# Stick-breaking attention values: the high and low pieces of V share one stationary operand, and two engines join the two halves of the result

A Trainium2 kernel in raw Bass, reviewed for correctness before it was run.

## The reference

~~~python
import math
import jax, jax.numpy as jnp
from jax import lax
import numpy as np
D_MODEL = 1024
BATCH = 1
SEQ = 1024
DEPTH = 1
MEM_LEN = 256
SB_HEADS = 8
SB_HEAD_DIM = D_MODEL // 16
SB_WIDTH = SB_HEADS * SB_HEAD_DIM
SB_BLOCK = 128
RET_HEADS = 4
RET_QK_DIM = D_MODEL // 8
RET_V_DIM = 2 * RET_QK_DIM
RET_QK_WIDTH = RET_HEADS * RET_QK_DIM
RET_V_WIDTH = RET_HEADS * RET_V_DIM
RET_CHUNK = 128
ROPE_BASE = 10000.0
N_BRANCHES = 2
OFF_SB_Q = 0
OFF_SB_K = OFF_SB_Q + SB_WIDTH
OFF_SB_V = OFF_SB_K + SB_WIDTH
OFF_RET_Q = OFF_SB_V + SB_WIDTH
OFF_RET_K = OFF_RET_Q + RET_QK_WIDTH
OFF_RET_V = OFF_RET_K + RET_QK_WIDTH
OFF_RET_G = OFF_RET_V + RET_V_WIDTH
OFF_GATE = OFF_RET_G + RET_V_WIDTH
IN_WIDTH = OFF_GATE + N_BRANCHES * D_MODEL
MEM_HEADS = 4
MEM_HEAD_DIM = D_MODEL // MEM_HEADS
FFN_HIDDEN = -(-8 * D_MODEL // (3 * 256)) * 256
DN_ALPHA = (2.0 * DEPTH) ** 0.25
DN_BETA = (8.0 * DEPTH) ** -0.25
LN_EPS = 1e-5
kernel_name = "hybrid_stickbreak_retention_deepnorm"
def layer_norm(x, g, b):
    xf = x.astype(jnp.float32)
    mu = jnp.mean(xf, -1, keepdims=True)
    var = jnp.mean(jnp.square(xf - mu), -1, keepdims=True)
    return ((xf - mu) * lax.rsqrt(var + LN_EPS)).astype(x.dtype) * g + b
def head_norm(x):
    xf = x.astype(jnp.float32)
    mu = jnp.mean(xf, -1, keepdims=True)
    var = jnp.mean(jnp.square(xf - mu), -1, keepdims=True)
    return (xf - mu) * lax.rsqrt(var + LN_EPS)
def rotary(x):
    S, d = x.shape[1], x.shape[-1]
    half = d // 2
    inv = 1.0 / (ROPE_BASE ** (jnp.arange(half, dtype=jnp.float32) / half))
    ang = jnp.arange(S, dtype=jnp.float32)[:, None] * inv[None, :]
    cos = jnp.cos(ang)[None, :, None, :]
    sin = jnp.sin(ang)[None, :, None, :]
    xf = x.astype(jnp.float32)
    x1, x2 = xf[..., :half], xf[..., half:]
    return jnp.concatenate([x1 * cos - x2 * sin, x1 * sin + x2 * cos], -1).astype(x.dtype)
def stick_breaking_attention(q, k, v):
    B, S, H, d = q.shape
    nb = S // SB_BLOCK
    qb = (q.astype(jnp.float32) * (d ** -0.5)).reshape(B, nb, SB_BLOCK, H, d).transpose(1, 0, 3, 2, 4)
    kf = k.astype(jnp.float32).transpose(0, 2, 1, 3)
    vf = v.astype(jnp.float32).transpose(0, 2, 1, 3)
    key_pos = jnp.arange(S)
    def one_block(args):
        q_blk, blk = args
        q_pos = blk * SB_BLOCK + jnp.arange(SB_BLOCK)
        mask = key_pos[None, :] < q_pos[:, None]
        z = jnp.einsum('bhqd,bhkd->bhqk', q_blk, kf)
        log_beta = jax.nn.log_sigmoid(z)
        log_rem = jnp.where(mask, jax.nn.log_sigmoid(-z), 0.0)
        later = lax.cumsum(log_rem, axis=3, reverse=True) - log_rem
        w = jnp.where(mask, jnp.exp(log_beta + later), 0.0)
        return jnp.einsum('bhqk,bhkd->bhqd', w, vf)
    out = lax.map(one_block, (qb, jnp.arange(nb)))
    return out.transpose(1, 0, 3, 2, 4).reshape(B, S, H * d)
def retention(q, k, v):
    B, S, H, dk = q.shape
    dv = v.shape[-1]
    nc = S // RET_CHUNK
    log_gamma = jnp.log1p(-jnp.exp2(-5.0 - jnp.arange(H, dtype=jnp.float32)))
    qc = (q.astype(jnp.float32) * (dk ** -0.5)).reshape(B, nc, RET_CHUNK, H, dk)
    kc = k.astype(jnp.float32).reshape(B, nc, RET_CHUNK, H, dk)
    vc = v.astype(jnp.float32).reshape(B, nc, RET_CHUNK, H, dv)
    idx = jnp.arange(RET_CHUNK, dtype=jnp.float32)
    rel = idx[:, None] - idx[None, :]
    decay = jnp.where(rel[None] >= 0,
                      jnp.exp(log_gamma[:, None, None] * jnp.maximum(rel, 0.0)[None]), 0.0)
    scores = jnp.einsum('bnihd,bnjhd->bnhij', qc, kc) * decay
    inner = jnp.einsum('bnhij,bnjhe->bnihe', scores, vc)
    k_decay = jnp.exp(log_gamma[None, :] * (RET_CHUNK - 1.0 - idx)[:, None])
    chunk_kv = jnp.einsum('bnjhd,jh,bnjhe->nbhde', kc, k_decay, vc)
    chunk_decay = jnp.exp(log_gamma * RET_CHUNK)[None, :, None, None]
    def step(state, kv):
        return state * chunk_decay + kv, state
    _, states = lax.scan(step, jnp.zeros((B, H, dk, dv), jnp.float32), chunk_kv)
    q_decay = jnp.exp(log_gamma[None, :] * (idx + 1.0)[:, None])
    cross = jnp.einsum('bnihd,ih,nbhde->bnihe', qc, q_decay, states)
    return (inner + cross).reshape(B, S, H, dv)
def memory_cross_attention(x, mem, w_q, w_kv, w_o):
    B, S, _ = x.shape
    q = (x @ w_q).reshape(B, S, MEM_HEADS, MEM_HEAD_DIM)
    kv = (mem @ w_kv).reshape(B, MEM_LEN, 2, MEM_HEADS, MEM_HEAD_DIM)
    k, v = kv[:, :, 0], kv[:, :, 1]
    s = jnp.einsum('bshd,bmhd->bhsm', q.astype(jnp.float32), k.astype(jnp.float32)) * (MEM_HEAD_DIM ** -0.5)
    p = jax.nn.softmax(s, axis=-1)
    o = jnp.einsum('bhsm,bmhd->bshd', p, v.astype(jnp.float32)).reshape(B, S, D_MODEL)
    return o.astype(x.dtype) @ w_o
def setup_inputs(seed: int = 0) -> dict:
    key = jax.random.key(seed)
    ks = jax.random.split(key, 24)
    nrm = lambda k, shape: jax.random.normal(k, shape, jnp.float32)
    def dense(k, fan_in, fan_out, scale=1.0):
        return nrm(k, (DEPTH, fan_in, fan_out)) * (fan_in ** -0.5) * scale
    gain = lambda k: 1.0 + 0.02 * nrm(k, (DEPTH, D_MODEL))
    bias = lambda k, n: 0.02 * nrm(k, (DEPTH, n))
    col_scale = jnp.concatenate([
        jnp.ones((OFF_SB_V,), jnp.float32),
        jnp.full((SB_WIDTH,), DN_BETA, jnp.float32),
        jnp.ones((2 * RET_QK_WIDTH,), jnp.float32),
        jnp.full((RET_V_WIDTH,), DN_BETA, jnp.float32),
        jnp.ones((RET_V_WIDTH + N_BRANCHES * D_MODEL,), jnp.float32)])
    mem_kv_scale = jnp.concatenate([jnp.ones((D_MODEL,), jnp.float32),
                                    jnp.full((D_MODEL,), DN_BETA, jnp.float32)])
    return {
        "x": nrm(ks[0], (BATCH, SEQ, D_MODEL)),
        "mem": nrm(ks[1], (BATCH, MEM_LEN, D_MODEL)),
        "w_in": dense(ks[2], D_MODEL, IN_WIDTH) * col_scale,
        "b_gate": bias(ks[3], N_BRANCHES * D_MODEL),
        "w_sb_o": dense(ks[4], SB_WIDTH, D_MODEL),
        "w_ret_o": dense(ks[5], RET_V_WIDTH, D_MODEL),
        "w_mix_o": dense(ks[6], D_MODEL, D_MODEL, DN_BETA),
        "ln1_g": gain(ks[7]),
        "ln1_b": bias(ks[8], D_MODEL),
        "w_mem_q": dense(ks[9], D_MODEL, D_MODEL),
        "w_mem_kv": dense(ks[10], D_MODEL, 2 * D_MODEL) * mem_kv_scale,
        "w_mem_o": dense(ks[11], D_MODEL, D_MODEL, DN_BETA),
        "ln2_g": gain(ks[12]),
        "ln2_b": bias(ks[13], D_MODEL),
        "w_ffn_in": dense(ks[14], D_MODEL, 2 * FFN_HIDDEN, DN_BETA),
        "w_ffn_out": dense(ks[15], FFN_HIDDEN, D_MODEL, DN_BETA),
        "ln3_g": gain(ks[16]),
        "ln3_b": bias(ks[17], D_MODEL),
    }
def reference(x, mem, w_in, b_gate, w_sb_o, w_ret_o, w_mix_o, ln1_g, ln1_b,
              w_mem_q, w_mem_kv, w_mem_o, ln2_g, ln2_b, w_ffn_in, w_ffn_out, ln3_g, ln3_b):
    B, S, _ = x.shape
    for l in range(DEPTH):
        h = x @ w_in[l]
        sb_q = h[..., OFF_SB_Q:OFF_SB_K].reshape(B, S, SB_HEADS, SB_HEAD_DIM)
        sb_k = h[..., OFF_SB_K:OFF_SB_V].reshape(B, S, SB_HEADS, SB_HEAD_DIM)
        sb_v = h[..., OFF_SB_V:OFF_RET_Q].reshape(B, S, SB_HEADS, SB_HEAD_DIM)
        r_q = rotary(h[..., OFF_RET_Q:OFF_RET_K].reshape(B, S, RET_HEADS, RET_QK_DIM))
        r_k = rotary(h[..., OFF_RET_K:OFF_RET_V].reshape(B, S, RET_HEADS, RET_QK_DIM))
        r_v = h[..., OFF_RET_V:OFF_RET_G].reshape(B, S, RET_HEADS, RET_V_DIM)
        r_g = h[..., OFF_RET_G:OFF_GATE]
        gates = jax.nn.sigmoid(h[..., OFF_GATE:] + b_gate[l]).reshape(B, S, N_BRANCHES, D_MODEL)
        y_sb = stick_breaking_attention(sb_q, sb_k, sb_v).astype(x.dtype) @ w_sb_o[l]
        ret = head_norm(retention(r_q, r_k, r_v)).reshape(B, S, RET_V_WIDTH)
        y_ret = (jax.nn.silu(r_g) * ret.astype(x.dtype)) @ w_ret_o[l]
        mix = (gates[:, :, 0] * y_sb + gates[:, :, 1] * y_ret) @ w_mix_o[l]
        x = layer_norm(DN_ALPHA * x + mix, ln1_g[l], ln1_b[l])
        xa = memory_cross_attention(x, mem, w_mem_q[l], w_mem_kv[l], w_mem_o[l])
        x = layer_norm(DN_ALPHA * x + xa, ln2_g[l], ln2_b[l])
        f = x @ w_ffn_in[l]
        ff = (jax.nn.silu(f[..., :FFN_HIDDEN]) * f[..., FFN_HIDDEN:]) @ w_ffn_out[l]
        x = layer_norm(DN_ALPHA * x + ff, ln3_g[l], ln3_b[l])
    return x
_drawn_inputs = setup_inputs
def setup_inputs(seed=0):
    import zlib
    import numpy as np
    out = dict(_drawn_inputs(seed))
    spreads = {}
    factors = {'b_gate': 38.346,
     'ln1_g': 7.769,
     'ln1_b': 8.092,
     'ln2_g': 7.929,
     'ln2_b': 7.542,
     'ln3_g': 8.162,
     'ln3_b': 8.212}
    for name, (base, spread) in spreads.items():
        noise = np.random.default_rng([zlib.crc32(name.encode()), seed]).standard_normal(out[name].shape)
        drawn = base * np.exp(spread * noise) if base else spread * noise
        out[name] = __import__('jax').numpy.asarray(drawn.astype(out[name].dtype))
    for name, factor in factors.items():
        out[name] = (out[name] * factor).astype(out[name].dtype)
    return out
~~~

## The kernel before

This version passed the check below.

Parts that the change does not touch are left out, as marked.

~~~python
from contextlib import ExitStack
import numpy as np
import concourse.bass as bass
from concourse import mybir
ALU = mybir.AluOpType
ACT = mybir.ActivationFunctionType
F32 = mybir.dt.float32
F32R = mybir.dt.float32r
AX_X = mybir.AxisListType.X
P = 128
D = 1024
SEQ = 1024
HALF = 512
KT = D // P
MEM = 256
SB_HEADS, SB_DIM = 8, 64
SB_PAIRS = SB_HEADS // 2
SB_WIDTH = SB_HEADS * SB_DIM
RET_HEADS, RET_QK, RET_V = 4, 128, 256
RET_WIDTH = RET_HEADS * RET_V
MEM_HEADS, MEM_DIM = 4, 256
FFN = 2816
FFN_TILES = FFN // P
ALPHA = 2.0 ** 0.25
EPS = 1e-5
QT = SEQ // P
MASKED = -1e30
BLK_SB_Q, BLK_SB_K, BLK_SB_V = 0, 4, 8
BLK_RET_Q, BLK_RET_K, BLK_RET_V, BLK_RET_G = 12, 16, 20, 28
BLK_GATE_SB, BLK_GATE_RET = 36, 44
CH_RET, CH_GRET, CH_SB, CH_GSB, CH_MIX, CH_MEM, CH_MO, CH_FFN = 0, 24, 40, 55, 64, 80, 104, 120
SRC_MIX, SRC_MEM, SRC_MO, SRC_FFN = 64, 72, 96, 104
U_RET, U_GRET, U_SB, U_GSB, U_MIX, U_MEM, U_MO, U_FFN = 0, 40, 56, 60, 74, 90, 114, 130
RU, XU = 10, 6
QUART = KT // 2
A11, A12, S2, S1, S3, A22, S4, A21 = range(8)
PLAIN_FORMS = (A11, A21, A12, A22)
PLAIN = 2
FORM_LIST = [(p, i) for p in range(PLAIN) for i in PLAIN_FORMS] + [
    (p, i) for p in range(PLAIN, FFN_TILES) for i in range(7)]
FORMS = len(FORM_LIST)
FORM_AT = {form: f for f, form in enumerate(FORM_LIST)}
PLAIN_PRODUCTS = 8 * PLAIN
PRODUCTS = PLAIN_PRODUCTS + 7 * (FFN_TILES - PLAIN)
SUMS = (S1, S2, S3, S4)
RING = 4
ADDS = KT - 1
TILES_BESIDE = {10: (0,), 11: (1, 2), 12: (3,), 13: (4, 5), 14: (6,), 15: (7,)}
TURN_ORDER = (2, 3, 0, 1)
QUARTER = 256
SLOTS, TURNS = 6, 3
FIRST_OUTS = 6
LAST_TILES = [range(k, min(k + 4, FFN_TILES)) for k in range(0, FFN_TILES, 4)]
ITEMS = 2 * FFN_TILES + len(LAST_TILES)
SECTIONS = ((0, 512), (512, 256), (768, 256))
TAIL_DVE = 5
TAIL_ORDER = (0, 1, 5, 2, 6, 3, 7, 4)
STEPS = SB_PAIRS * QT
EARLY = 3
def f32(ap):
    return ap.bitcast(F32)
def half(hf):
    return slice(hf * HALF, (hf + 1) * HALF)
def layer_program(nc, xT, memT, stream8, params, rope, consts, ret_branch, mid_x, hidden_store, outT):
    ctx = ExitStack()
    with ctx:
        def sem(name):
            return ctx.enter_context(nc.semaphore(name))
        def sb(stack, name, shape, dt=F32):
            return stack.enter_context(nc.sbuf_tensor(name, shape, dt))
        with ExitStack() as st:
            far_hi, far_lo = sb(st, "far_hi", [P, 16, HALF], F32R), sb(st, "far_lo", [P, 16, HALF], F32R)
        x_hi = sb(ctx, "x_hi", [P, KT, SEQ], F32R)
        x_lo = sb(ctx, "x_lo", [P, KT, SEQ], F32R)
        sq_hi, sq_lo, sk_hi, sk_lo, sv_hi, sv_lo, beta = [], [], [], [], [], [], []
        def stick_set(stack, j):
            for to, name in ((sq_hi, "sq_hi"), (sq_lo, "sq_lo"), (sk_hi, "sk_hi"), (sk_lo, "sk_lo")):
                to.append(sb(stack, f"{name}{j}", [P, SEQ], F32R))
            for to, name in ((sv_hi, "sv_hi"), (sv_lo, "sv_lo")):
                to.append(sb(stack, f"{name}{j}", [P, QT, P], F32R))
            beta.append(sb(stack, f"beta{j}", [P, 2, SEQ]))
        with ExitStack() as st:
            stick_set(st, 1)
        with ExitStack() as st:
            held = sb(st, "held", [P, 4, HALF])
            gated = sb(st, "gated", [P, SEQ])
            hidden = sb(st, "hidden", [P, 2, SEQ])
            sb(st, "gap0", [P, D])
            w_early = sb(st, "w_early", [P, 2, D], F32R)
        with ExitStack() as st:
            y_acc = sb(st, "y_acc", [P, KT, HALF])
            y_total, y_total_sq, y_mean2, y_rstd = (
                sb(st, n, [P, HALF]) for n in ("y_total", "y_total_sq", "y_mean2", "y_rstd"))
        acc = sb(ctx, "acc", [P, KT, SEQ])
        w_raw = sb(ctx, "w_raw", [P, 2, D])
        w_hi = [sb(ctx, f"w_hi{s}", [P, D], F32R) for s in range(2)]
        w_lo = [sb(ctx, f"w_lo{s}", [P, D], F32R) for s in range(2)]
        par = sb(ctx, "par", [P, 64])
# ... lines 99 to 104 left out
        with ExitStack() as st:
            rq_hi, rq_lo = sb(st, "rq_hi", [P, SEQ], F32R), sb(st, "rq_lo", [P, SEQ], F32R)
            rk_hi, rk_lo = sb(st, "rk_hi", [P, SEQ], F32R), sb(st, "rk_lo", [P, SEQ], F32R)
            rv_hi, rv_lo = sb(st, "rv_hi", [P, QT, RET_V], F32R), sb(st, "rv_lo", [P, QT, RET_V], F32R)
            tmp_a, tmp_b = sb(st, "tmp_a", [P, SEQ]), sb(st, "tmp_b", [P, SEQ])
            with ExitStack() as s2:
# ... lines 111 to 114 left out
            ret_out = sb(st, "ret_out", [P, 2, HALF])
            rt_sum, rt_sq = sb(st, "rt_sum", [P, HALF]), sb(st, "rt_sq", [P, HALF])
            rt_sum_hi, rt_sum_lo, rt_sq_hi, rt_sq_lo = (
                sb(st, n, [P, HALF], F32R) for n in ("rt_sum_hi", "rt_sum_lo", "rt_sq_hi", "rt_sq_lo"))
            r_mean2, r_rstd = sb(st, "r_mean2", [P, HALF]), sb(st, "r_rstd", [P, HALF])
            silu_g = sb(st, "silu_g", [P, 2, SEQ])
            diag = sb(st, "diag", [P, P])
            ret_ones = sb(st, "ret_ones", [P, P], F32R)
        with ExitStack() as st:
            ret_hi, ret_lo = sb(st, "ret_hi", [P, KT, SEQ], F32R), sb(st, "ret_lo", [P, KT, SEQ], F32R)
            gate_ret = sb(st, "gate_ret", [P, 2, SEQ])
        with ExitStack() as st:
            sb_out = sb(st, "sb_out", [P, 4, SEQ])
            with ExitStack() as s2:
                stick_set(s2, 0)
                stick = sb(s2, "stick", [P, 2, SEQ + 1])
                wT_hi, wT_lo = sb(s2, "wT_hi", [P, 2, SEQ], F32R), sb(s2, "wT_lo", [P, 2, SEQ], F32R)
                vT = sb(s2, "vT", [P, SEQ])
            for pieces in (sq_hi, sq_lo, sk_hi, sk_lo, sv_hi, sv_lo, beta):
                pieces.reverse()
            gate_sb = sb(st, "gate_sb", [P, EARLY, SEQ])
            with ExitStack() as s2:
                sb(s2, "gap1", [P, SEQ])
                sbo_hi, sbo_lo = sb(s2, "sbo_hi", [P, 4, SEQ], F32R), sb(s2, "sbo_lo", [P, 4, SEQ], F32R)
                gate_late = sb(s2, "gate_late", [P, KT - EARLY, SEQ])
        with ExitStack() as st:
            a_hi, a_lo = [], []
            for hf in range(2):
                a_hi.append(sb(st, f"a_hi{hf}", [P, KT, HALF], F32R))
                a_lo.append(sb(st, f"a_lo{hf}", [P, KT, HALF], F32R))
            square = sb(st, "square", [P, 2, HALF])
            sb(st, "gap4", [P, 2, HALF])
            total_hi, total_lo, total_sq_hi, total_sq_lo = (
                sb(st, n, [P, HALF], F32R) for n in ("total_hi", "total_lo", "total_sq_hi", "total_sq_lo"))
            ln_mean2, ln_var = sb(st, "ln_mean2", [P, HALF]), sb(st, "ln_var", [P, HALF])
        with ExitStack() as st:
            t_hi, t_lo = {}, {}
# ... lines 152 to 191 left out
        unit = ctx.enter_context(nc.psum_tensor("unit", [P, 2, SEQ], F32))
        aux = ctx.enter_context(nc.psum_tensor("aux", [P, 4, HALF], F32))
# ... lines 194 to 199 left out
        x_hi_done, x_split = sem("x_hi_done"), sem("x_split")
        unit_ready = sem("unit_ready")
        unit_drained = [sem(f"unit_drained{s}") for s in range(2)]
        rope_loaded, rope_products, rotated, rot_hi, rot_split = (
            sem(n) for n in ("rope_loaded", "rope_products", "rotated", "rot_hi", "rot_split"))
        rv_hi_done = sem("rv_hi_done")
        rz_ready, rp_hi_done, diag_masked, diag_hi, diag_lo, rp_split = (
            sem(n) for n in ("rz_ready", "rp_hi_done", "diag_masked", "diag_hi", "diag_lo", "rp_split"))
        ret_copied, rt_added, rt_hi, rt_split, norm_ready = (
            sem(n) for n in ("ret_copied", "rt_added", "rt_hi", "rt_split", "norm_ready"))
        r_mean_sq, r_var, r_std, r_rstd_ready, ret_centered, ret_normed, ret_gated = (
            sem(n) for n in ("r_mean_sq", "r_var", "r_std", "r_rstd_ready", "ret_centered", "ret_normed", "ret_gated"))
        ret_hi_done, ret_split = sem("ret_hi_done"), sem("ret_split")
        stick_edge, fill_ready, fill_drained = sem("stick_edge"), sem("fill_ready"), sem("fill_drained")
        qk_hi, fill_hi, v_turned, sv_hi_done, sv_split, z_ready, z_masked, z_read, stick_scanned = (
            sem(n) for n in ("qk_hi", "fill_hi", "v_turned", "sv_hi_done", "sv_split", "z_ready", "z_masked", "z_read",
                             "stick_scanned"))
        acc_saved, acc_back = sem("acc_saved"), sem("acc_back")
        w_ready, wt_ready, wt_hi, wt_split, sbo_ready, sbo_stored = (
            sem(n) for n in ("w_ready", "wt_ready", "wt_hi", "wt_split", "sbo_ready", "sbo_stored"))
        sbo_hi_done, sbo_split, branch_summed = sem("sbo_hi_done"), sem("sbo_split"), sem("branch_summed")
        mem_loaded, mem_hi_done, mem_split = sem("mem_loaded"), sem("mem_hi_done"), sem("mem_split")
        mkq_hi, s_ready, least_ready, exp_done, inv_ready, prob_ready = (
            sem(n) for n in ("mkq_hi", "s_ready", "least_ready", "exp_done", "inv_ready", "prob_ready"))
        turn_ready, turn_hi, turn_split = sem("turn_ready"), sem("turn_hi"), sem("turn_split")
        t_ready, t_hi_done, t_split_pool, t_split_dve, form_summed = (
            sem(n) for n in ("t_ready", "t_hi_done", "t_split_pool", "t_split_dve", "form_summed"))
        p1_held, u2_held, p5_held, u3_held, c11_done, c22_done, c21_done, c12_done = (
            sem(n) for n in ("p1_held", "u2_held", "p5_held", "u3_held", "c11_done", "c22_done", "c21_done", "c12_done"))
        mid_stored = [sem(f"mid_stored{j}") for j in range(2)]
        gate_ready, hidden_ready = sem("gate_ready"), sem("hidden_ready")
        hidden_stored = [sem(f"hidden_stored{j}") for j in range(2)]
        o_loaded, h_loaded = [sem(f"o_loaded{j}") for j in range(2)], x_loaded[1:1 + TURNS]
        pool_tiles = sem("pool_tiles")
        h_hi_done, h_split, tile_done = (sem(n) for n in ("h_hi_done", "h_split", "tile_done"))
        out_stored = (sem("out_stored"), *x_loaded[1 + TURNS:3 + TURNS])
        y_reloaded = (x_loaded[0], x_loaded[3 + TURNS])
        class Norm:
# ... lines 238 to 316 left out
        def section(s):
            c0, n = SECTIONS[s]
            return slice(c0 % HALF, c0 % HALF + n)
        def stat_bank(s, j):
            return out_bank((6, 2, 4)[s] + j)[:, 0:SECTIONS[s][1]]
# ... lines 322 to 407 left out
        def _(pool):
# ... lines 409 to 480 left out
            for g in range(STEPS):
                n = (g % QT + 1) * P
                for hd in range(2):
                    pool.wait_ge(stick_scanned, 2 * g + hd + 1)
                    pool.tensor_tensor(beta[g % 2][:, hd, 0:n], beta[g % 2][:, hd, 0:n],
                                       stick[:, hd, SEQ - n + 1:SEQ + 1], ALU.mult).then_inc(w_ready, 1)
                    if g in FILL_SPLITS:
                        (single_lo if hd else single_hi)(FILL_SPLITS[g])
# ... lines 489 to 526 left out
        def _(pe):
# ... lines 528 to 570 left out
            with pe.Fori(0, RET_HEADS) as h:
# ... lines 572 to 602 left out
                def state_values():
                    u = free_unit(U_RET, RU, h, 8)
                    pe.wait_ge(rp_split, h * 10 + 4)
                    for e in range(2):
                        w = slice(e * P, (e + 1) * P)
                        triple(u[:, e * HALF:(e + 1) * HALF], state_hi[:, w], state_lo[:, w], rq_hi[:, HALF:SEQ],
                               rq_lo[:, HALF:SEQ], True, False)
# ... lines 610 to 615 left out
                def values(t):
# ... lines 617 to 621 left out
                    for e in range(2):
                        c0 = e * HALF + q0 - hf * HALF
                        x = triple(u[:, c0:c0 + n], rv_hi[:, kb, e * P:(e + 1) * P], rv_lo[:, kb, e * P:(e + 1) * P],
                                   rp_hi[:, t % 2, 0:n], rp_lo[:, t % 2, 0:n], kb == 0, kb == last_kb)
                    if kb == last_kb:
# ... lines 627 to 667 left out
            def logits(g):
                p, qt = divmod(g, QT)
                q, n = slice(qt * P, (qt + 1) * P), (qt + 1) * P
                if g == 0:
                    pe.wait_ge(unit_drained[0], U_SB // 2 + 2)
# ... lines 673 to 676 left out
                if p and qt == 0:
                    pe.wait_ge(fill_hi, 4 * p)
                a_hi, a_lo, b_hi, b_lo = sq_hi[p % 2], sq_lo[p % 2], sk_hi[p % 2], sk_lo[p % 2]
                for c0 in range(0, n, HALF):
                    c1 = min(n, c0 + HALF)
                    for l, r, start, stop in ((a_hi, b_hi, True, False), (a_hi, b_lo, False, False),
                                              (a_lo, b_hi, False, True)):
                        if p and qt == 0 and r is b_lo:
                            pe.wait_ge(fill_drained, 6 * p - 2)
                        for hd in range(2):
                            rows = slice(hd * SB_DIM, (hd + 1) * SB_DIM)
                            x = pe.matmul(unit[:, hd, c0:c1], l[rows, q], r[rows, c0:c1], start=start, stop=stop,
                                          skip_group_check=True)
                            if stop and c1 == n:
                                x.then_inc(z_ready, 1)
            def turn_w(g, hd):
                pe.wait_ge(w_ready, 2 * g + hd + 1)
                pe.wait_ge(wt_split, 2 * g + hd)
                for b in range(g % QT + 1):
                    x = pe.transpose(aux[:, b // 4, b % 4 * P:(b % 4 + 1) * P], beta[g % 2][:, hd, b * P:(b + 1) * P],
                                     ident[:])
                x.then_inc(wt_ready, 1)
            def turn_v_half(p, part):
                if part:
# ... lines 701 to 703 left out
                for b in range(4):
                    x = pe.transpose(unit[:, 1, HALF + b * P:HALF + (b + 1) * P],
                                     vT[:, (4 * part + b) * P:(4 * part + b + 1) * P], ident[:])
                x.then_inc(v_turned if p or part == 0 else unit_ready, 1)
            def values_split(p, part):
                if p or part == 0:
                    pe.wait_ge(sv_split, v_count(p, part))
                else:
                    pe.wait_ge(unit_drained[1], U_SB // 2 + 2)
            def sb_values(g, hd):
                p, qt = divmod(g, QT)
                pe.wait_ge(wt_hi, 2 * g + hd + 1)
                if hd == 0:
                    if qt in (0, 4):
                        values_split(p, qt // 4)
                    if g and qt % 2 == 0:
                        pe.wait_ge(sbo_stored, g)
                c0 = hd * 2 * P + qt % 2 * P
                out = aux[0:SB_DIM, 2, c0:c0 + P]
                v = slice(hd * SB_DIM, (hd + 1) * SB_DIM)
                for b in range(qt + 1):
                    keys = slice(b * P, (b + 1) * P)
                    pe.matmul(out, sv_hi[p % 2][:, b, v], wT_hi[:, hd, keys], start=b == 0, stop=False,
                              skip_group_check=True)
                    pe.matmul(out, sv_lo[p % 2][:, b, v], wT_hi[:, hd, keys], start=False, stop=False,
                              skip_group_check=True)
                pe.wait_ge(wt_split, 2 * g + hd + 1)
                for b in range(qt + 1):
                    keys = slice(b * P, (b + 1) * P)
                    x = pe.matmul(out, sv_hi[p % 2][:, b, v], wT_lo[:, hd, keys], start=False, stop=b == qt,
                                  skip_group_check=True)
                if qt % 2 and hd:
                    x.then_inc(sbo_ready, 1)
            def fill(use, ks):
                kind, c, hf = fill_use(use)
                s = c % 2
                for k in ks:
                    wk = slice(k * P, (k + 1) * P)
                    if k == 0:
                        pe.wait_ge(fill_drained, use)
                        if hf == 0:
                            pe.wait_ge(w_split, c + 1)
                    x = pe.matmul(aux[:, 3, :], w_hi[s][:, wk], x_lo[:, k, half(hf)], start=(k == 0), stop=False,
                                  skip_group_check=True)
                    if k == 0 and hf == 0:
                        x.then_inc(chunk_started, 1)
                    pe.matmul(aux[:, 3, :], w_hi[s][:, wk], x_hi[:, k, half(hf)], start=False, stop=False,
                              skip_group_check=True)
                    x = pe.matmul(aux[:, 3, :], w_lo[s][:, wk], x_hi[:, k, half(hf)], start=False, stop=(k == KT - 1),
# ... lines 753 to 758 left out
            for g in range(STEPS + 1):
                p, qt = divmod(g, QT)
                if g:
                    turn_w(g - 1, 0)
# ... lines 763 to 799 left out
            def residual(m, chunk, first):
                def tiles(q, ks, **how):
                    hf = q // KT
                    return project(chunk + q, q % 2, [(residual_bank(q), slice(0, HALF))], a_hi[hf], a_lo[hf], ks=ks,
                                   arrived=None if q % KT > 1 else (m.a_hi, m.a_split), before=hf * KT, **how)
                for q in range(2):
# ... lines 806 to 815 left out
            def mem_chunk(h, c, u, j, begins=True):
                return project(h * 6 + (CH_MEM + c), c % 2, [(u[:, j * HALF:j * HALF + MEM], slice(0, MEM))],
                               mem_hi, mem_lo, begins=begins)
            def mem_queries(h, c, u):
# ... lines 820 to 828 left out
            def mem_head(h, more):
                base = U_MEM + 4
                def scores(hf, ends_chunk=False):
                    for dt in range(2):
                        pe.wait_ge(mkq_hi, h * 3 + (2 + dt))
                        for part, (q_part, k_part) in enumerate(((mq_hi, mk_hi), (mq_hi, mk_lo), (mq_lo, mk_hi))):
                            if part == 2:
                                pe.wait_ge(unit_drained[dt], h * 3 + (U_MEM // 2 + 2))
                            for tt in range(4):
                                tok = slice((hf * 4 + tt) * P, (hf * 4 + tt + 1) * P)
                                x = pe.matmul(aux[:, 2 * hf + tt // 2, tt % 2 * MEM:(tt % 2 + 1) * MEM],
                                              q_part[:, dt, tok], k_part[:, dt, :], start=dt == part == 0 and tt % 2 == 0,
# ... lines 841 to 1080 left out
        def _(act):
# ... lines 1082 to 1168 left out
            act.wait_ge(unit_ready, U_SB + 1)
            act.activation(sq_hi[0][:], unit[:, 0, :], ACT.Copy, scale=SB_DIM ** -0.5).then_inc(qk_hi, 1)
            act.wait_ge(unit_ready, U_SB + 2)
            act.activation(sk_hi[0][:], unit[:, 1, :], ACT.Copy).then_inc(qk_hi, 1)
            act.wait_ge(unit_ready, U_SB + 3)
            act.activation(vT[:], unit[:, 0, :], ACT.Copy).then_inc(unit_drained[0], 1)
            def read_z(g, hd):
                n = (g % QT + 1) * P
                act.wait_ge(z_masked, 2 * g + hd + 1)
                act.activation(beta[g % 2][:, hd, 0:n], unit[:, hd, 0:n], ACT.Sigmoid)
                act.activation(stick[:, hd, SEQ - n:SEQ], unit[:, hd, 0:n], ACT.Sigmoid, scale=-1.0).then_inc(z_read, 1)
            def split_w(g, hd):
                n = (g % QT + 1) * P
                act.wait_ge(wt_ready, 2 * g + hd + 1)
                act.activation(wT_hi[:, hd, 0:n], aux[:, 0:2, :].rearrange("p b t -> p (b t)")[:, 0:n], ACT.Copy
                               ).then_inc(wt_hi, 1)
            def drain_fill(use):
                kind, c, hf = fill_use(use)
# ... lines 1187 to 1194 left out
                elif kind == "k":
                    act.activation(sk_hi[(use // 6 + 1) % 2][:, half(hf)], aux[:, 3, :], ACT.Copy).then_inc(fill_hi, 1)
                else:
                    act.activation(sq_hi[(use // 6 + 1) % 2][:, half(hf)], aux[:, 3, :], ACT.Copy, scale=SB_DIM ** -0.5
                                   ).then_inc(fill_hi, 1)
            act.wait_ge(acc_saved, 16 * KT)
            for g in range(STEPS + 1):
                p, qt = divmod(g, QT)
                if g:
                    split_w(g - 1, 0)
                if g < STEPS:
                    read_z(g, 0)
                if g:
                    split_w(g - 1, 1)
                if g < STEPS:
                    read_z(g, 1)
                    if qt < 2:
                        if p or qt == 0:
                            act.wait_ge(v_turned, v_count(p, qt))
                        else:
                            act.wait_ge(unit_ready, U_SB + 4)
                        act.activation(sv_hi[p % 2][:, 4 * qt:4 * qt + 4, :],
                                       unit[:, 1, half(1)].rearrange("p (t d) -> p t d", d=P), ACT.Copy
                                       ).then_inc(sv_hi_done, 1)
                    if g in FILL_ENDS:
                        drain_fill(FILL_ENDS[g])
                if g and g % 2 == 0:
                    pair, two = (g - 1) // QT, (g - 1) % QT // 2
                    act.wait_ge(sbo_ready, g // 2)
                    for hd in range(2):
                        act.activation(sb_out[hd * SB_DIM:(hd + 1) * SB_DIM, pair, two * 2 * P:(two + 1) * 2 * P],
                                       aux[0:SB_DIM, 2, hd * 2 * P:(hd + 1) * 2 * P], ACT.Copy).then_inc(sbo_stored, 1)
            act.wait_ge(sbo_stored, 8 * SB_PAIRS)
            for n in range(KT):
                act.dma_start(acc[:, n, :], ret_branch[n]).then_inc(acc_back, 16)
            for k in range(4):
                act.wait_ge(sbo_stored, 8 * SB_PAIRS)
                act.activation(sbo_hi[:, k, :], sb_out[:, k, :], ACT.Copy).then_inc(sbo_hi_done, 1)
            for j in range(4):
                n = EARLY + j
                act.wait_ge(unit_ready, U_GSB + j + 1)
                act.activation(gate_late[:, j, :], unit[:, j % 2, :], ACT.Sigmoid, bias=par[:, 48 + n:49 + n]
                               ).then_inc(unit_drained[j % 2], 1)
            for hf in range(2):
                act.wait_ge(unit_ready, U_GSB + 5 + hf)
                act.activation(gate_late[:, 4, half(hf)], unit[:, hf, half(hf)], ACT.Sigmoid, bias=par[:, 55:56]
                               ).then_inc(unit_drained[hf], 1)
            def split_a(m, hf, k):
                act.activation(a_hi[hf][:, k, :], acc[:, k, half(hf)], ACT.Copy).then_inc(m.a_hi, 1)
            def single_hi(c):
# ... lines 1245 to 1304 left out
            def mem_unit(s):
                return unit[:, s, :].rearrange("p (a t) -> p a t", a=2)[:, :, 0:MEM]
            def keys(h, k):
                act.wait_ge(unit_ready, h * XU + k)
                act.activation(mk_hi[:], mem_unit(0), ACT.Copy, scale=-MEM_DIM ** -0.5).then_inc(mkq_hi, 1)
# ... lines 1310 to 1589 left out
        def _(dve):
# ... lines 1591 to 1598 left out
            with dve.Fori(0, RET_HEADS) as h:
                def ready(k):
                    dve.wait_ge(unit_ready, h * RU + (U_RET + k + 1))
                for w in range(2):
# ... lines 1603 to 1613 left out
                    dve.wait_ge(unit_drained[w], h * 5 + 1)
                    dve.tensor_tensor(tmp_a[:], tmp_a[:], tmp_b[:], ALU.add).then_inc(rotated, 1)
                    dve.wait_ge(rot_hi, h * 2 + (w + 1))
                    dve.tensor_tensor((rq_lo, rk_lo)[w][:], tmp_a[:], f32((rq_hi, rk_hi)[w][:]), ALU.subtract
# ... lines 1618 to 1622 left out
                def add_blocks(hf):
                    dve.wait_ge(ret_copied, h * 2 + (hf + 1))
                    dve.wait_ge(rt_split, h * 2 + hf)
                    dve.tensor_tensor(rt_sum[:], head_out(hf)[:, 0, :], head_out(hf)[:, 1, :], ALU.add).then_inc(rt_added, 1)
                    dve.wait_ge(unit_drained[(7 + hf) % 2], h * 5 + (4 + hf))
                    dve.tensor_tensor(rt_sq[:], tmp_b[:, 0:HALF], tmp_b[:, HALF:SEQ], ALU.add).then_inc(rt_added, 1)
                def sums_hi(hf):
                    dve.wait_ge(norm_ready, h * 2 + hf)
# ... lines 1631 to 1638 left out
                def center(hf):
# ... lines 1640 to 1642 left out
                    dve.scalar_tensor_tensor(out=r_rstd[:], in0=aux[:, head_bank(hf, 1), :], scalar=EPS, in1=r_mean2[:],
                                             op0=ALU.add, op1=ALU.subtract).then_inc(r_var, 1)
                    dve.tensor_tensor(head_out(hf), head_out(hf), aux[:, head_bank(hf, 0), None, :].to_broadcast([P, 2, HALF]),
                                      ALU.subtract
# ... lines 1647 to 1706 left out
            dve.wait_ge(qk_hi, 1)
            dve.scalar_tensor_tensor(out=sq_lo[0][:], in0=unit[:, 0, :], scalar=SB_DIM ** -0.5, in1=f32(sq_hi[0][:]),
                                     op0=ALU.mult, op1=ALU.subtract).then_inc(unit_drained[0], 1)
            dve.wait_ge(qk_hi, 2)
            dve.tensor_tensor(sk_lo[0][:], unit[:, 1, :], f32(sk_hi[0][:]), ALU.subtract).then_inc(unit_drained[1], 1)
            def mask_z(g):
                n = (g % QT + 1) * P
                dve.wait_ge(z_ready, 2 * g + 2)
                dve.tensor_tensor(unit[:, :, n - P:n], unit[:, :, n - P:n], neg[:, None, :].to_broadcast([P, 2, P]),
                                  ALU.add).then_inc(z_masked, 2)
            def scan(g, hd):
                n = (g % QT + 1) * P
                dve.wait_ge(z_read, 2 * g + hd + 1)
                left = stick[:, hd, SEQ - n:SEQ]
                dve.tensor_tensor_scan(left[:, ::-1], left[:, ::-1], left[:, ::-1], 1.0, ALU.mult, ALU.bypass
                                       ).then_inc(stick_scanned, 1)
            def split_w(g, hd):
                n = (g % QT + 1) * P
                dve.wait_ge(wt_hi, 2 * g + hd + 1)
                dve.tensor_tensor(wT_lo[:, hd, 0:n], aux[:, 0:2, :].rearrange("p b t -> p (b t)")[:, 0:n],
                                  f32(wT_hi[:, hd, 0:n]), ALU.subtract).then_inc(wt_split, 1)
            def drain_fill(use):
                kind, c, hf = fill_use(use)
# ... lines 1730 to 1732 left out
                if kind == "k":
                    dve.tensor_tensor(sk_lo[j][:, half(hf)], aux[:, 3, :], f32(sk_hi[j][:, half(hf)]), ALU.subtract
                                      ).then_inc(fill_drained, 1)
                elif kind == "q":
                    dve.scalar_tensor_tensor(out=sq_lo[j][:, half(hf)], in0=aux[:, 3, :], scalar=SB_DIM ** -0.5,
                                             in1=f32(sq_hi[j][:, half(hf)]), op0=ALU.mult, op1=ALU.subtract
                                             ).then_inc(fill_drained, 1)
            for g in range(STEPS + 1):
                p, qt = divmod(g, QT)
                if g:
                    split_w(g - 1, 0)
                if g < STEPS:
                    mask_z(g)
                    scan(g, 0)
                if g:
                    split_w(g - 1, 1)
                if g < STEPS:
                    scan(g, 1)
                    if qt < 2:
                        dve.wait_ge(sv_hi_done, 2 * p + qt + 1)
                        dve.tensor_tensor(sv_lo[p % 2][:, 4 * qt:4 * qt + 4, :],
                                          unit[:, 1, half(1)].rearrange("p (t d) -> p t d", d=P),
                                          f32(sv_hi[p % 2][:, 4 * qt:4 * qt + 4, :]), ALU.subtract
                                          ).then_inc(sv_split if p or qt == 0 else unit_drained[1], 1)
                    if g in FILL_ENDS:
                        drain_fill(FILL_ENDS[g])
            dve.wait_ge(acc_back, 16 * KT)
            for k in range(4):
                dve.wait_ge(sbo_hi_done, k + 1)
                dve.tensor_tensor(sbo_lo[:, k, :], sb_out[:, k, :], f32(sbo_hi[:, k, :]), ALU.subtract
                                  ).then_inc(sbo_split, 1)
            def add_branch(n):
                j = n % 2
                dve.wait_ge(unit_ready, U_GSB + 6 + n + 1)
                if n < EARLY:
                    dve.wait_ge(fill_drained, FILLS)
                    gate = gate_sb[:, n, :]
                else:
                    dve.wait_ge(unit_drained[0], U_GSB // 2 + 3)
                    dve.wait_ge(unit_drained[1], U_GSB // 2 + 3)
                    gate = gate_late[:, n - EARLY, :]
                dve.tensor_tensor(gate, gate, unit[:, j, :], ALU.mult).then_inc(unit_drained[j], 1)
                dve.wait_ge(unit_drained[j], U_GSB // 2 + 4 + n // 2)
                dve.tensor_tensor(acc[:, n, :], acc[:, n, :], gate, ALU.add).then_inc(branch_summed, 1)
            def split_a(m, hf, k):
                dve.wait_ge(m.a_hi, hf * KT + k + 1)
# ... lines 1779 to 1785 left out
            def residual(m, first, q):
# ... lines 1787 to 1789 left out
                dve.scalar_tensor_tensor(out=r, in0=f32(x_hi[:, n, half(hf)]), scalar=ALPHA, in1=residual_bank(q),
                                         op0=ALU.mult, op1=ALU.add).then_inc(unit_drained[q % 2], 1)
                dve.wait_ge(unit_drained[q % 2], first // 2 + q // 2 + 1)
                dve.scalar_tensor_tensor(out=r, in0=f32(x_lo[:, n, half(hf)]), scalar=ALPHA, in1=r, op0=ALU.mult,
                                         op1=ALU.add).then_inc(m.summed, 1)
                if n == 0:
                    return
                dve.wait_ge(m.summed, q + 1)
                if n > 1:
                    dve.wait_ge(m.total_added, ADDS * hf + n - 1)
                dve.tensor_tensor(total, acc[:, 0, half(hf)] if n == 1 else total, r, ALU.add
                                  ).then_inc(m.total_added, 1)
            def add_square(m, q):
                hf, n = divmod(q, KT)
                dve.wait_ge(m.squared, q + 1)
                if n > 1:
                    dve.wait_ge(m.square_added, ADDS * hf + n - 1)
                dve.tensor_tensor(total_sq, square[:, 0, :] if n == 1 else total_sq, square[:, n % 2, :], ALU.add
                                  ).then_inc(m.square_added, 1)
            def total_lo_parts(m, hf):
# ... lines 1810 to 1814 left out
            def variance(m, hf):
                dve.wait_ge(m.mean_sq, hf + 1)
                dve.scalar_tensor_tensor(out=ln_var[:], in0=aux[:, 2 + hf, :], scalar=EPS, in1=ln_mean2[:],
                                         op0=ALU.add, op1=ALU.subtract).then_inc(m.var, 1)
            def invert(m, hf):
                dve.wait_ge(m.std, hf + 1)
# ... lines 1821 to 1864 left out
            residual_halves(n1, U_MIX, n1.done)
            def keys(h):
                dve.wait_ge(mkq_hi, h * 3 + 1)
                dve.scalar_tensor_tensor(out=mk_lo[:], in0=unit[:, 0, :].rearrange("p (a t) -> p a t", a=2)[:, :, 0:MEM],
# ... lines 1869 to 1990 left out
            def sum_c11(p):
                dve.wait_ge(unit_ready, product_count(p, A12))
                dve.wait_ge(p1_held, p - PLAIN + 1)
                dve.wait_ge(hidden_ready, 2 * p - 1)
                dve.tensor_tensor(gated[:, half(0)], held[:, 0, :], product_bank(p, A12), ALU.add).then_inc(c11_done, 1)
            def sum_c22(p):
                dve.wait_ge(unit_ready, product_count(p, S3))
# ... lines 1998 to 2008 left out
            def sum_c12(p):
                dve.wait_ge(unit_ready, product_count(p, S4))
                dve.wait_ge(u2_held, p - PLAIN + 1)
                dve.wait_ge(hidden_ready, 2 * p)
                dve.tensor_tensor(gated[:, half(1)], held[:, 1, :], product_bank(p, S4), ALU.add).then_inc(c12_done, 1)
            def gate_hidden(p, hf):
                dve.wait_ge(gate_ready, 2 * p + hf + 1)
# ... lines 2016 to 2044 left out
            def y_sum(j, o, bank, cols):
# ... lines 2046 to 2048 left out
                dve.scalar_tensor_tensor(out=r, in0=r, scalar=ALPHA, in1=bank[:, 0:cols.stop - cols.start], op0=ALU.mult,
                                         op1=ALU.add).then_inc(n2.summed, 1)
            def y_add(j, o, cols):
                n = cols.stop - cols.start
# ... lines 2053 to 2071 left out
            def y_variance(s):
                n = SECTIONS[s][1]
                dve.wait_ge(n2.mean_sq, (3, 4, 6)[s])
                dve.scalar_tensor_tensor(out=y_rstd[:, 0:n], in0=stat_bank(s, 1), scalar=EPS, in1=y_mean2[:, 0:n],
                                         op0=ALU.add, op1=ALU.subtract).then_inc(n2.var, 1)
            def y_invert(s):
                n = SECTIONS[s][1]
# ... lines 2079 to 2157 left out
FILL_USE = (0, 0, 1, 1, 2, 3, 4, 5)
# ... lines 2159 to 2163 left out
FILL_ENDS = {8 * p + qt: 6 * p + FILL_USE[qt] for p in range(SB_PAIRS) for qt in (1, 3, 4, 5, 6, 7)}
FILL_SPLITS = {8 * p + qt: CH_SB + 4 + 3 * p + j for p in range(SB_PAIRS) for j, qt in enumerate((2, 4, 6))}
FILLS = 6 * SB_PAIRS
# ... lines 2167 to 2210 left out
def kernel(x, mem, w_in, b_gate, w_sb_o, w_ret_o, w_mix_o, ln1_g, ln1_b, w_mem_q, w_mem_kv, w_mem_o, ln2_g, ln2_b,
# ... lines 2212 to 2228 left out
    args = [nc.dram_tensor(n, a.shape, mybir.dt.from_np(a.dtype), kind="ExternalInput").ap() for n, a in arrays.items()]
    args.append(nc.dram_tensor("outT", (D, SEQ), F32, kind="ExternalOutput").ap())
    for n, tiles in (("ret_branch", KT), ("mid_x", KT), ("hidden_store", FFN_TILES)):
        args.insert(-1, nc.dram_tensor(n, (tiles, P, SEQ), F32, kind="Internal").ap())
# ... lines 2233 to 2236 left out
~~~

## The change

The weighted sum over V needs three products per key block: high by high, low by high and high by low. The change stores the high and low pieces of each head side by side in `sv`, so one 128-column matmul forms the first two products, on PSUM partitions 0 to 63 and 64 to 127. The third product is added onto the lower half. ScalarE then copies one half of each head's result into `sb_out` and VectorE adds the other half, which removes a third of the matmuls in this part.

~~~diff
--- before.py
+++ after.py
@@ -71,14 +71,13 @@
         with ExitStack() as st:
             far_hi, far_lo = sb(st, "far_hi", [P, 16, HALF], F32R), sb(st, "far_lo", [P, 16, HALF], F32R)
         x_hi = sb(ctx, "x_hi", [P, KT, SEQ], F32R)
         x_lo = sb(ctx, "x_lo", [P, KT, SEQ], F32R)
-        sq_hi, sq_lo, sk_hi, sk_lo, sv_hi, sv_lo, beta = [], [], [], [], [], [], []
+        sq_hi, sq_lo, sk_hi, sk_lo, sv, beta = [], [], [], [], [], []
         def stick_set(stack, j):
             for to, name in ((sq_hi, "sq_hi"), (sq_lo, "sq_lo"), (sk_hi, "sk_hi"), (sk_lo, "sk_lo")):
                 to.append(sb(stack, f"{name}{j}", [P, SEQ], F32R))
-            for to, name in ((sv_hi, "sv_hi"), (sv_lo, "sv_lo")):
-                to.append(sb(stack, f"{name}{j}", [P, QT, P], F32R))
+            sv.append(sb(stack, f"sv{j}", [P, 2 * QT, 2, SB_DIM], F32R))
             beta.append(sb(stack, f"beta{j}", [P, 2, SEQ]))
         with ExitStack() as st:
             stick_set(st, 1)
         with ExitStack() as st:
@@ -129,9 +128,9 @@
                 stick_set(s2, 0)
                 stick = sb(s2, "stick", [P, 2, SEQ + 1])
                 wT_hi, wT_lo = sb(s2, "wT_hi", [P, 2, SEQ], F32R), sb(s2, "wT_lo", [P, 2, SEQ], F32R)
                 vT = sb(s2, "vT", [P, SEQ])
-            for pieces in (sq_hi, sq_lo, sk_hi, sk_lo, sv_hi, sv_lo, beta):
+            for pieces in (sq_hi, sq_lo, sk_hi, sk_lo, sv, beta):
                 pieces.reverse()
             gate_sb = sb(st, "gate_sb", [P, EARLY, SEQ])
             with ExitStack() as s2:
                 sb(s2, "gap1", [P, SEQ])
@@ -214,10 +213,10 @@
         qk_hi, fill_hi, v_turned, sv_hi_done, sv_split, z_ready, z_masked, z_read, stick_scanned = (
             sem(n) for n in ("qk_hi", "fill_hi", "v_turned", "sv_hi_done", "sv_split", "z_ready", "z_masked", "z_read",
                              "stick_scanned"))
         acc_saved, acc_back = sem("acc_saved"), sem("acc_back")
-        w_ready, wt_ready, wt_hi, wt_split, sbo_ready, sbo_stored = (
-            sem(n) for n in ("w_ready", "wt_ready", "wt_hi", "wt_split", "sbo_ready", "sbo_stored"))
+        w_ready, wt_ready, wt_hi, wt_split, sbo_ready, sbo_copied, sbo_stored = (
+            sem(n) for n in ("w_ready", "wt_ready", "wt_hi", "wt_split", "sbo_ready", "sbo_copied", "sbo_stored"))
         sbo_hi_done, sbo_split, branch_summed = sem("sbo_hi_done"), sem("sbo_split"), sem("branch_summed")
         mem_loaded, mem_hi_done, mem_split = sem("mem_loaded"), sem("mem_hi_done"), sem("mem_split")
         mkq_hi, s_ready, least_ready, exp_done, inv_ready, prob_ready = (
             sem(n) for n in ("mkq_hi", "s_ready", "least_ready", "exp_done", "inv_ready", "prob_ready"))
@@ -718,21 +717,15 @@
                         values_split(p, qt // 4)
                     if g and qt % 2 == 0:
                         pe.wait_ge(sbo_stored, g)
                 c0 = hd * 2 * P + qt % 2 * P
-                out = aux[0:SB_DIM, 2, c0:c0 + P]
-                v = slice(hd * SB_DIM, (hd + 1) * SB_DIM)
                 for b in range(qt + 1):
-                    keys = slice(b * P, (b + 1) * P)
-                    pe.matmul(out, sv_hi[p % 2][:, b, v], wT_hi[:, hd, keys], start=b == 0, stop=False,
-                              skip_group_check=True)
-                    pe.matmul(out, sv_lo[p % 2][:, b, v], wT_hi[:, hd, keys], start=False, stop=False,
-                              skip_group_check=True)
+                    pe.matmul(aux[:, 2, c0:c0 + P], sv[p % 2][:, 2 * b + hd, :, :].rearrange("p a d -> p (a d)"),
+                              wT_hi[:, hd, b * P:(b + 1) * P], start=b == 0, stop=False, skip_group_check=True)
                 pe.wait_ge(wt_split, 2 * g + hd + 1)
                 for b in range(qt + 1):
-                    keys = slice(b * P, (b + 1) * P)
-                    x = pe.matmul(out, sv_hi[p % 2][:, b, v], wT_lo[:, hd, keys], start=False, stop=b == qt,
-                                  skip_group_check=True)
+                    x = pe.matmul(aux[0:SB_DIM, 2, c0:c0 + P], sv[p % 2][:, 2 * b + hd, 0, :],
+                                  wT_lo[:, hd, b * P:(b + 1) * P], start=False, stop=b == qt, skip_group_check=True)
                 if qt % 2 and hd:
                     x.then_inc(sbo_ready, 1)
             def fill(use, ks):
                 kind, c, hf = fill_use(use)
@@ -1212,19 +1205,20 @@
                         if p or qt == 0:
                             act.wait_ge(v_turned, v_count(p, qt))
                         else:
                             act.wait_ge(unit_ready, U_SB + 4)
-                        act.activation(sv_hi[p % 2][:, 4 * qt:4 * qt + 4, :],
-                                       unit[:, 1, half(1)].rearrange("p (t d) -> p t d", d=P), ACT.Copy
+                        act.activation(sv[p % 2][:, 8 * qt:8 * qt + 8, 0, :],
+                                       unit[:, 1, half(1)].rearrange("p (t d) -> p t d", d=SB_DIM), ACT.Copy
                                        ).then_inc(sv_hi_done, 1)
                     if g in FILL_ENDS:
                         drain_fill(FILL_ENDS[g])
                 if g and g % 2 == 0:
                     pair, two = (g - 1) // QT, (g - 1) % QT // 2
                     act.wait_ge(sbo_ready, g // 2)
                     for hd in range(2):
+                        other = slice((1 - hd) * SB_DIM, (2 - hd) * SB_DIM)
                         act.activation(sb_out[hd * SB_DIM:(hd + 1) * SB_DIM, pair, two * 2 * P:(two + 1) * 2 * P],
-                                       aux[0:SB_DIM, 2, hd * 2 * P:(hd + 1) * 2 * P], ACT.Copy).then_inc(sbo_stored, 1)
+                                       aux[other, 2, hd * 2 * P:(hd + 1) * 2 * P], ACT.Copy).then_inc(sbo_copied, 1)
             act.wait_ge(sbo_stored, 8 * SB_PAIRS)
             for n in range(KT):
                 act.dma_start(acc[:, n, :], ret_branch[n]).then_inc(acc_back, 16)
             for k in range(4):
@@ -1749,14 +1743,22 @@
                 if g < STEPS:
                     scan(g, 1)
                     if qt < 2:
                         dve.wait_ge(sv_hi_done, 2 * p + qt + 1)
-                        dve.tensor_tensor(sv_lo[p % 2][:, 4 * qt:4 * qt + 4, :],
-                                          unit[:, 1, half(1)].rearrange("p (t d) -> p t d", d=P),
-                                          f32(sv_hi[p % 2][:, 4 * qt:4 * qt + 4, :]), ALU.subtract
+                        dve.tensor_tensor(sv[p % 2][:, 8 * qt:8 * qt + 8, 1, :],
+                                          unit[:, 1, half(1)].rearrange("p (t d) -> p t d", d=SB_DIM),
+                                          f32(sv[p % 2][:, 8 * qt:8 * qt + 8, 0, :]), ALU.subtract
                                           ).then_inc(sv_split if p or qt == 0 else unit_drained[1], 1)
                     if g in FILL_ENDS:
                         drain_fill(FILL_ENDS[g])
+                if g and g % 2 == 0:
+                    pair, two = (g - 1) // QT, (g - 1) % QT // 2
+                    for hd in range(2):
+                        rows = slice(hd * SB_DIM, (hd + 1) * SB_DIM)
+                        dve.wait_ge(sbo_copied, g - 1 + hd)
+                        out = sb_out[rows, pair, two * 2 * P:(two + 1) * 2 * P]
+                        dve.tensor_tensor(out, out, aux[rows, 2, hd * 2 * P:(hd + 1) * 2 * P], ALU.add
+                                          ).then_inc(sbo_stored, 1)
             dve.wait_ge(acc_back, 16 * KT)
             for k in range(4):
                 dve.wait_ge(sbo_hi_done, k + 1)
                 dve.tensor_tensor(sbo_lo[:, k, :], sb_out[:, k, :], f32(sbo_hi[:, k, :]), ALU.subtract
~~~

## The check

The check is the build for the chip, then a run in the instruction-level simulator with its race detector on. The run must end, and the outputs must be finite and agree with the reference within bounds. The ways it can end:

A. it passes
B. a data race: two accesses to the same memory (SBUF, PSUM or DRAM) that nothing orders, a PSUM bank conflict among them
C. a semaphore race: a wait that different increments can meet, or an increment or clear that is not ordered with a wait and can change what the wait sees
D. deadlock or hang: instructions wait on each other for ever, whether the build finds the cycle, the simulator stops, or the run times out
E. NaN or inf turns up in an output or on the way
F. wrong values: finite, but they differ from the reference by more than the check allows
G. a read of memory that was never written or still holds another tile's data, or an access out of bounds
H. the build refuses the kernel: no space, an operand or instruction that the hardware rules do not allow, or a check of the builder such as low-precision accumulation
I. the chip stops the program with an error

## The review, before the run

**Layout of `sv`.** `[P, 2*QT, 2, SB_DIM]` is 2048 words, the same as the old `sv_hi` plus `sv_lo`, so no later address moves. The transposed V block has columns `hd*64+d`. Read with `d=SB_DIM`, four blocks give eight entries, and `8*qt` plus `2*b'+hd` matches the reader's `2 * b + hd`. `"p a d -> p (a d)"` is contiguous. `sv` is in the `reverse()` tuple. Safe.

**Order on `sv`.** ScalarE writes part 0 and VectorE writes part 1 after `sv_hi_done`. PE passes `values_split` at `qt` 0 and 4 before its first matmul. Steps 0 to 3 read entries 0 to 7 only, so writing entries 8 to 15 at `qt == 1` does not overlap them. Safe.

**PSUM accumulation.** The `start` matmul covers all four quadrants of bank 2 and sets the bits of its columns. The 64-row matmuls with `wT_lo` then add onto rows 0 to 63. Each group ends before the next `start` in that bank. Rows 64 to 127 get no `stop`, but that flag has no effect on the chip and `skip_group_check=True` is set. Every word read has been written.

**Arithmetic.** For `hd=0`, `sb_out[0:64]` gets aux 64:128 and then adds aux 0:64. For `hd=1`, `sb_out[64:128]` gets aux 0:64 and then adds aux 64:128. Both give the full sum. The VectorE add takes only one PSUM input.

**Counts.** At even trip g, `sbo_copied` goes from g-2 to g. VectorE waits for g-1, then g. `sbo_stored` reaches g after trip g, which is what `pe.wait_ge(sbo_stored, g)` needs, and it ends at 32 = `8 * SB_PAIRS`.

**Deadlock.** VectorE's trip g+1 opens with `split_w(g, 0)`, which already needs ScalarE's trip g+1. The new wait at the end of trip g therefore adds no cycle. PE needs only `wt_split` from trip g before it raises `sbo_ready`.

**Reuse of bank 2 and `sb_out`.** `sbo_stored` now follows both readers, so PE cannot overwrite early. `sbo_hi` is formed after 32 stores. `sbo_lo` is ordered through `sbo_hi_done`.

**Least trusted: the two readers of aux bank 2.** ScalarE issues its `hd=0` copy and then its `hd=1` copy with no wait between them. The `hd=1` copy has `other` = 0:64 and reads `aux[0:64, 2, 256:512]`. VectorE's first add waits only for `sbo_copied >= g - 1`, that is, for the `hd=0` copy. It then reads `aux[0:64, 2, 0:256]`.

At g=2, `sbo_copied` becomes 1 and VectorE starts on rows 0:64 while ScalarE starts its second copy on rows 0:64. The columns are disjoint, but the bank is the same and so are quadrants 0 and 1. Nothing orders the two. This repeats on all 16 even trips.

The Trainium skill's PSUM page says two engines on one bank and quadrant collide even when both only read and their columns are disjoint. The visible older code hands a PSUM bank from ScalarE to VectorE by a semaphore after ScalarE's last read of it, as in `wt_hi` and `sv_hi_done`. Waiting for `sbo_copied >= g` before the first add would close this.

The doubt is whether the race detector counts a pair of reads. If it looks only for pairs with a write, the kernel passes.

**Smaller risk.** One semaphore is added. `h_loaded`, `y_reloaded` and part of `out_stored` reuse `x_loaded`, which hints that semaphores may be scarce. The visible ones number about 92.

Chances: A 36%, B 49%, C 2%, D 3%, E 1%, F 2%, G 1%, H 5%, I 1%.

Forecast: B

## The result

The version failed with a data race.

~~~text
PsumBankConflict: PSUM bank conflict (core 0): DVE READ(aux) and the earlier Activation READ(aux) both use PSUM bank 6, partitions 0-31, and nothing orders them: the earlier instruction is Activation instruction #168 and engine DVE is only synchronized with Activation instructions through #167. Two engines may not access one 2048-byte PSUM bank within the same 32-partition quadrant at the same time, reads included and whether or not their bytes overlap (here partitions 0-63 on Activation and 0-63 on DVE): the bank is one single-ported RAM per partition and the hardware does not arbitrate. On trn2 the NEFF runs to completion and NRT reports TRAINIUM_NC_ERROR_TYPE_PSUM_COLLISION (NRT_EXEC_COMPLETED_WITH_ERR, code 1004), a colliding read can return corrupted data and a colliding Activation or DVE write is mostly dropped; measured for every pairing of a PE write, an Activation read or write and a DVE read or write in one block, clean across quadrants and across banks. Order the two with a semaphore wait, or put them on different banks. (neuron-cc's scheduler fences such pairs, in a pass concourse does not run; Tile serializes the accesses to each PSUM bank.)
Prior Instruction I-10960 : ACT Activation out=[dt.float32@sb_out_set+262144:[[4096, 64], [1, 256]]] in=[dt.float32@aux_set+1280:[[2048, 64], [1, 256]], 0, 1, 0] func=ActivationFunctionType.Copy  update:S[sbo_copied]++1
Current Instruction I-13480 : DVE TensorTensor wait:S[sbo_copied]>=1 out=[dt.float32@sb_out_set:[[4096, 64], [1, 256]]] in=[dt.float32@sb_out_set:[[4096, 64], [1, 256]], dt.float32@aux_set+1024:[[2048, 64], [1, 256]]] op=AluOpType.add  update:S[sbo_stored]++1
  F
~~~

## The repair

A later version passed the same check. Against the failing version:

~~~diff
--- before.py
+++ after.py
@@ -1746,21 +1746,21 @@
                         dve.wait_ge(sv_hi_done, 2 * p + qt + 1)
                         dve.tensor_tensor(sv[p % 2][:, 8 * qt:8 * qt + 8, 1, :],
                                           unit[:, 1, half(1)].rearrange("p (t d) -> p t d", d=SB_DIM),
                                           f32(sv[p % 2][:, 8 * qt:8 * qt + 8, 0, :]), ALU.subtract
                                           ).then_inc(sv_split if p or qt == 0 else unit_drained[1], 1)
                     if g in FILL_ENDS:
                         drain_fill(FILL_ENDS[g])
                 if g and g % 2 == 0:
                     pair, two = (g - 1) // QT, (g - 1) % QT // 2
+                    dve.wait_ge(sbo_copied, g)
                     for hd in range(2):
                         rows = slice(hd * SB_DIM, (hd + 1) * SB_DIM)
-                        dve.wait_ge(sbo_copied, g - 1 + hd)
                         out = sb_out[rows, pair, two * 2 * P:(two + 1) * 2 * P]
                         dve.tensor_tensor(out, out, aux[rows, 2, hd * 2 * P:(hd + 1) * 2 * P], ALU.add
                                           ).then_inc(sbo_stored, 1)
             dve.wait_ge(acc_back, 16 * KT)
             for k in range(4):
                 dve.wait_ge(sbo_hi_done, k + 1)
                 dve.tensor_tensor(sbo_lo[:, k, :], sb_out[:, k, :], f32(sbo_hi[:, k, :]), ALU.subtract
                                   ).then_inc(sbo_split, 1)
             def add_branch(n):
~~~

## Why

**The fault.** Before the change, ScalarE was the only visible engine to read the attention result in `aux[:, 2, :]`: two `act.activation` copies, each followed by `sbo_stored`. The change adds VectorE as a second reader of the same PSUM bank, with a wait that releases it one copy too early:

`dve.wait_ge(sbo_copied, g - 1 + hd)`

ScalarE makes two copies on each even trip from g = 2 on, and each raises `sbo_copied` by one. After the trips up to an even g it stands at g. The value g - 1 therefore means that the first copy of this trip is done and the second may be running.

**The order of events.** The message shows `wait:S[sbo_copied]>=1`. With g even, g - 1 + hd = 1 gives only g = 2 and hd = 0, so the clash is on trip 2, the first that makes copies.

- ScalarE's `hd=0` copy reads `aux[64:128, 2, 0:256]` and raises `sbo_copied` to 1. This is the Activation instruction that VectorE is synchronized through, #167.
- ScalarE goes on to its `hd=1` copy, #168, with no wait between. Here `other` is `slice(0, 64)`, so it reads `aux[0:64, 2, 256:512]`. The printed input `aux_set+1280` is 1024 + 256, and the output `sb_out_set+262144` is 64 rows of 4096 elements, the start of partition 64.
- VectorE's `hd=0` add, released at 1, reads `aux[0:64, 2, 0:256]`, printed as `aux_set+1024`.

Columns 0 to 255 and 256 to 511 are disjoint and both accesses are reads, so no byte is disputed. Both lie in one 2 KiB bank, which the tool numbers 6, and in quadrants 0 and 1. Nothing orders #168 against the add.

The swap of halves is what makes the rows meet. The `hd=1` copy takes the lower half from `other`, and the `hd=0` add takes the lower half from `rows`. The second add is safe in the failing version too, because it waits for g and so for both copies.

**The repair.** `dve.wait_ge(sbo_copied, g)` now stands before the `for hd` loop, and the old wait inside it is gone. At value g both copies of the trip have completed, so both adds follow ScalarE's last read of the bank in that trip. ScalarE's next copies are held back as well: they need `sbo_ready`, which PE raises only after `pe.wait_ge(sbo_stored, g)`, and the adds raise `sbo_stored`.

This is a cure, because the two accesses are now ordered on every even trip. The two lines that move the wait are the whole diff, so nothing in it is unrelated. The layout of `sv`, the 128-row and 64-row accumulation and the remaining counts are unchanged, and the later version passed with them.

**Not settled.** The failing run stopped at this conflict, so its output values are not shown. The time lost because the first add waits for the second copy was not measured.

## On a chip

Probably, where the copy and the add overlap in time: the Trainium skill's PSUM page reports that a ScalarE read and a VectorE read of one bank and quadrant raised the collision error on trn2 even at disjoint columns, and that colliding readers mostly got wrong data. How often the two would overlap in this kernel was not run.

## The review in hindsight

The forecast was right and so was its cause. The step that decided it was counting the new wait at g = 2, where `sbo_copied` at 1 covers only the `hd=0` copy, and then writing out the rows of the next copy (`other` = 0:64) beside the rows of the first add. The tool names exactly that pair, with #167 as the last synchronized copy and #168 as the one left open. The repair is the wait for g that the review proposed.

The one real weakness is in the chances. "The doubt is whether the race detector counts a pair of reads" left A at 36%, although the review had already cited the rule that two reads collide. The check's own text also lists a PSUM bank conflict under B. Together these pointed to a conflict that the check would report. The older waits on `wt_hi` and `sv_hi_done` are weaker evidence, because VectorE there also reads the high piece that ScalarE has just written and would need the wait in any case.

## What to carry to other kernels

When a change gives a PSUM bank a second reading engine, compare the two engines by bank and 32-partition quadrant, not by bytes or columns. Two reads also need an order. If one engine works on the same bank and quadrants in several instructions with no wait between them, a semaphore value that covers only the first leaves the rest open, so the other engine should wait for the count after the last one. Where halves are swapped between loop trips, write out the partition range of each access in each trip, since instructions of different trips may meet.
